# A change to a kernel

A Trainium2 kernel in raw Bass. Each change is traced through the code before it is run; then its result is given, and at the end why.

## The inputs

From the reference program:

~~~python
D_MODEL = 1024
BATCH = 1
SEQ = 1024
DEPTH = 1
DEC_BATCH = 1
DEC_SEQ = 512
PAST_LEN = 128
N_ATT_HEADS = 4
ATT_QK_DIM = 64
ATT_V_DIM = 2 * ATT_QK_DIM
ATT_QK_WIDTH = N_ATT_HEADS * 2 * ATT_QK_DIM
ATT_WIDTH = N_ATT_HEADS * ATT_V_DIM
Q_BLOCK = 128
REL_BUCKETS = 32
REL_MAX_DIST = 128
SSM_D_INNER = D_MODEL
SSM_HEAD_DIM = 64
SSM_HEADS = SSM_D_INNER // SSM_HEAD_DIM
SSM_GROUPS = 2
SSM_HEADS_PER_GROUP = SSM_HEADS // SSM_GROUPS
SSM_STATE = 64
SSM_CONV = 3
SSM_CHUNK = 128
CONV_CH = SSM_D_INNER + 2 * SSM_GROUPS * SSM_STATE
IN_WIDTH = 2 * ATT_QK_WIDTH + ATT_WIDTH + SSM_D_INNER + CONV_CH + 2 * SSM_HEADS
N_EXPERTS = 16
CAPACITY_FACTOR = 2
EXPERT_FF = D_MODEL
PLE_DIM = 256
EPS = 1e-6
kernel_name = 'hybrid_diffattn_ssd_ec_encoder'
~~~

The reference program's inputs, by name, type and shape:

~~~text
x_prompt: float32 [1, 1024, 1024]
x_sample: float32 [1, 512, 1024]
p_prompt: float32 [1, 1, 1024, 256]
p_sample: float32 [1, 1, 512, 256]
rel_bias: float32 [32, 8]
g_mix: float32 [1, 1024]
w_in: float32 [1, 1024, 3872]
conv_w: float32 [1, 3, 1280]
conv_b: float32 [1, 1280]
dt_bias: float32 [1, 2, 16]
a_log: float32 [1, 2, 16]
d_skip: float32 [1, 16]
g_ssm_norm: float32 [1, 1024]
lam_params: float32 [1, 4, 64]
g_subln: float32 [1, 128]
w_att_up: float32 [1, 512, 1024]
w_ssm_up: float32 [1, 1024, 1024]
w_gate: float32 [1, 1024, 2048]
b_gate: float32 [1, 2048]
w_out: float32 [1, 1024, 1024]
g_ffn: float32 [1, 1024]
w_router: float32 [1, 1024, 16]
w_exp_gate: float32 [1, 16, 1024, 1024]
w_exp_up: float32 [1, 16, 1024, 1024]
w_exp_down: float32 [1, 16, 1024, 1024]
w_ple_gate: float32 [1, 1024, 1024]
b_ple_gate: float32 [1, 1024]
w_ple_proj: float32 [1, 256, 1024]
g_final: float32 [1024]
~~~

## The kernel

This version passes the check below. Parts that the changes do not touch are left out, as marked.

~~~python
import math
from contextlib import ExitStack
import concourse.bass as bass
from concourse import mybir
from concourse.alu_op_type import AluOpType as ALU
F32 = mybir.dt.float32
F32R = mybir.dt.float32r
U32 = mybir.dt.uint32
ACT = mybir.ActivationFunctionType
X = mybir.AxisListType.X
P = 128
D = 1024
KT = D // P
T1, T2 = 1024, 512
T = T1 + T2
TT = T // P
TT1 = T1 // P
BLK = 512
NB = T // BLK
HEADS, QK, VD = 4, 64, 128
QKW, VW = HEADS * 2 * QK, HEADS * VD
SH, SP_, SG, SN = 16, 64, 2, 64
XBC = D + 2 * SG * SN
NE, CF = 16, 2
# ... lines 25 to 29 left out
WIN = 256
# ... lines 31 to 33 left out
    def __init__(self, eng, sem, base=0):
        self.eng, self.sem, self.base, self.n = eng, sem, base, 0
# ... lines 36 to 50 left out
    def sem(name):
        used.append(nc.alloc_semaphore(prefix + name))
        return used[-1]
# ... lines 54 to 67 left out
def turn_and_split(nc, rows, gain_row, ident, u_hi, u_lo, w_in, table, one_hot, w_raw, w_hi, w_lo, line):
    W = rows.shape[-1]
    K = W // P
    RING = 4
    WC = w_raw.shape[-1]
# ... lines 73 to 75 left out
        sb = lambda n, s, d=F32: ctx.enter_context(nc.sbuf_tensor("nu_" + n, s, d))
        sem = stage_semaphores(nc, ctx, "nu_")
        gain, idn, eps = sb("gain", [P, W]), sb("idn", [P, P]), sb("eps", [P, 1])
        xt, xn = sb("xt", [P, RING, W]), sb("xn", [P, 2, W])
        ssq, var, root, rstd, fix = (sb(n, [P, 2]) for n in ("ssq", "var", "root", "rstd", "fix"))
# ... lines 81 to 84 left out
        consts_in, set_up, x_in = sem("consts_in"), sem("set_up"), [sem("x_in%d" % r) for r in range(RING)]
# ... lines 86 to 172 left out
def project(nc, u_hi, u_lo, w_in, w_raw, w_hi, w_lo, line, ident, u_hi_d, u_lo_d, qkT_d, v_d, zgT_d, xbcT_d, dt_d, line_d, w_gate, gate_tiles, gw_raw, gw_hi, gw_lo):
    WC, RING = WIN, 6
# ... lines 175 to 193 left out
    with ExitStack() as ctx:
        sb = lambda n, s, d=F32: ctx.enter_context(nc.sbuf_tensor(n, s, d))
        sem = stage_semaphores(nc, ctx, "pj_")
# ... lines 197 to 301 left out
        def _(pe):
            def channels_first(u, s, g):
                pe.wait_ge(w_split, u + 3)
                for j in range(G_CH):
                    m, b = j // NB, j % NB
                    pe.wait_ge(ps_free, g + (j + 1))
                    terms = [(w, v, k) for w, v in ((w_hi, u_hi), (w_lo, u_hi), (w_hi, u_lo)) for k in range(KT)]
# ... lines 309 to 311 left out
            def tokens_first(u, s, g):
                pe.wait_ge(w_split, u + 3)
                for t in range(G_TOK):
                    pe.wait_ge(ps_free, g + (t + 1))
                    terms = [(v, w, k) for v, w in ((u_hi, w_hi), (u_hi, w_lo), (u_lo, w_hi)) for k in range(KT)]
# ... lines 317 to 319 left out
            def steps_of_tokens(u, s, g):
                pe.wait_ge(w_split, u + 3)
                for b in range(NB):
                    pe.wait_ge(ps_free, g + (b + 1))
                    toks = slice(b * BLK, (b + 1) * BLK)
                    terms = [(v, k) for v in (u_hi, u_lo) for k in range(KT)]
# ... lines 326 to 341 left out
def convolve(nc, u_hi, u_lo, w_gate, gate_tiles, w_raw, w_hi, w_lo, xbcT_d, taps_d, ident, xb_d, bcT_d, g_d, dt_d, dt_bias, a_log, tri_d, decay_d, wgt, etot):
# ... lines 343 to 346 left out
    UNITS = [(i, col, blk) for i, col in enumerate(gate_tiles) for blk in range(NB)]
    NG, NTL = len(UNITS), len(gate_tiles)
    LATE = 5
    STEPS = max(XT + LATE, NG)
    NC, H = TT, SH
    SERIES = [1.0 / n for n in (17, 15, 13, 11, 9, 7, 5, 3)]
    PREP = 3 + 5 + len(SERIES) - 1 + 5
    with ExitStack() as ctx:
        sb = lambda n, s, d=F32: ctx.enter_context(nc.sbuf_tensor("cv_" + n, s, d))
        sem = stage_semaphores(nc, ctx, "cv_")
        idn = sb("idn", [P, P])
        raw, mix, gated, nat = sb("raw", [P, 2, T]), sb("mix", [P, 2, T]), sb("gated", [P, 2, T]), sb("nat", [P, 2, TT, P])
        taps = sb("taps", [P, 2, 4])
        gst = sb("gst", [P, 2, BLK])
        tri, ones = sb("tri", [P, 4, P]), sb("ones", [P, P])
        dtb, alog, amp = sb("dtb", [P, 2 * H]), sb("alog", [P, 2 * H]), sb("amp", [P, 2 * H])
        dtr, mag, ex, num, sq, acc, dts, a_, acs, be, rest = (sb(n, [P, NC, 2 * H]) for n in ("dtr", "mag", "ex", "num", "sq", "acc", "dts", "a", "acs", "be", "rest"))
        aT, bTs = sb("aT", [P, 2, 3, P], F32R), sb("bTs", [P, 2, 3, P], F32R)
        ps = ctx.enter_context(nc.psum_tensor("cv_ps", [P, 2, 3 * BLK], F32))
        ps_g = ctx.enter_context(nc.psum_tensor("cv_ps_g", [P, 2, BLK], F32))
        idn_in, landed, step = sem("idn_in"), [sem("landed0"), sem("landed1")], sem("step")
# ... lines 368 to 370 left out
        consts_in, prep, prep_exp, sums_done, be_made = sem("consts_in"), sem("prep"), sem("prep_exp"), sem("sums_done"), sem("be_made")
# ... lines 372 to 494 left out
        def _(pe):
            for n in range(STEPS):
                s = n % 2
                if n < NG:
                    i, _, blk = UNITS[n]
                    toks = slice(blk * BLK, (blk + 1) * BLK)
# ... lines 501 to 504 left out
                    terms = [(w, u, k) for w, u in ((w_hi, u_hi), (w_hi, u_lo), (w_lo, u_hi)) for k in range(KT)]
# ... lines 506 to 544 left out
        def _(sp):
# ... lines 546 to 552 left out
            for n in range(STEPS):
                s = n % 2
                if n < NG:
# ... lines 556 to 559 left out
                    sp.dma_start(g_d[col // KT, col % KT, blk], gst[:, s]).then_inc(g_out[s], 16)
                if n == LATE + 2:
# ... lines 562 to 564 left out
                if 0 <= n - LATE < XT:
                    m = n - LATE
                    sp.wait_ge(copied, m + 1)
                    sp.dma_start(xb_out[:, :, m * P:(m + 1) * P], nat[:, m % 2]).then_inc(nat_out[m % 2], 16)
                    if m == XT - 1:
                        for half in range(2):
                            sp.dma_start(bcT_d[XT - 2 + half], gated[:, half]).then_inc(t_out, 16)
# ... lines 572 to 575 left out
                sp.wait_ge(g_out[s], 16 * (NG // 2))
def attend(nc, qkT_d, v_d, line_d, lam_params, ident, o_d):
    BW = 2 * T1 - P
    UNITS = [(head, g0, b, L) for head in range(HEADS) for g0, L in ((0, T1), (T1, T2)) for b in range(L // P)]
    NU, PER, LATE = len(UNITS), TT, 4
# ... lines 581 to 588 stand in the diff
        idn = sb("idn", [P, P])
        raw = sb("raw", [P, 2, T])
        q_hi, q_lo = sb("q_hi", [P, 2, T], F32R), sb("q_lo", [P, 2, T], F32R)
        k_hi, k_lo = sb("k_hi", [P, 2, T], F32R), sb("k_lo", [P, 2, T], F32R)
        v = sb("v", [P, 2, TT, P])
# ... lines 594 to 597 left out
        o = sb("o", [P, 2, TT, P])
        low, tot = sb("low", [P, 2, 2]), sb("tot", [P, 2, 2])
        inv, ratio = sb("inv", [P, LATE + 2, 2]), sb("ratio", [P, 2])
        lp, lprod, lsum, lexp, ldif, lam = sb("lp", [P, 4, QK]), sb("lprod", [P, 2, QK]), sb("lsum", [P, 2]), sb("lexp", [P, 2]), sb("ldif", [P, 1]), sb("lam", [P, 1])
# ... lines 602 to 610 stand in the diff
        pv_full, o_copied = sem("pv_full"), sem("o_copied")
# ... lines 612 to 660 stand in the diff
                    act.wait_ge(turned, j + 1)
                    if j >= 2:
                        act.wait_ge(pv_full, j - 1)
                    act.activation(aT[:, j % 2, 0:L], ps_t[:, 0:L], ACT.Copy).then_inc(aT_done, 1)
                if k >= LATE:
                    j = k - LATE
                    head, g0, b, L = UNITS[j]
                    act.wait_ge(pv_full, j + 1)
                    if j % PER == 0 and head >= 2:
                        act.wait_ge(o_stored[head % 2], 16 * (head // 2))
                    whole = inv[:, j % (LATE + 2), 0:1]
# ... lines 672 to 691 stand in the diff
                    if k % PER == 0:
                        dve.wait_ge(bias_landed[hs], 32 * (P // REP) * (head // 2 + 1))
                    at = (T1 - P) - b * P
                    if k >= 2:
                        dve.wait_ge(mixed, k - 1)
                    dve.wait_ge(sc_full, k + 1)
                    for m in range(2):
                        dve.tensor_tensor_reduce(S[:, k % 2, m, 0:L], ps_s[:, m, 0:L], bias[:, hs, m, at:at + L], 1.0, 3.0e38, ALU.add, ALU.min, low[:, k % 2, m:m + 1]).then_inc(least, 1)
                if 1 <= k < NU + 1:
# ... lines 701 to 703 left out
                    each = inv[:, j % (LATE + 2)]
                    if j >= LATE + 2:
                        dve.wait_ge(o_copied, j - LATE - 1)
                    dve.reciprocal(each, tot[:, z]).then_inc(inverted, 1)
                    dve.wait_ge(inverted, j + 1)
                    dve.scalar_tensor_tensor(out=ratio[:, z:z + 1], in0=each[:, 1:2], scalar=lam[:], in1=tot[:, z, 0:1], op0=ALU.mult, op1=ALU.mult).then_inc(weighed, 1)
                    if j >= 2:
                        dve.wait_ge(turned, j - 1)
                    dve.wait_ge(weighed, j + 1)
# ... lines 713 to 725 stand in the diff
                        keys = slice(g0 + c * BLK, g0 + (c + 1) * BLK)
                        for i, (q, kk) in enumerate(((q_hi, k_hi), (q_hi, k_lo), (q_lo, k_hi))):
                            for m in range(2):
                                rows = slice(QK * m, QK * (m + 1))
                                last = pe.matmul(ps_s[:, m, c * BLK:(c + 1) * BLK], q[rows, hs, q0:q0 + P], kk[rows, hs, keys], start=i == 0, stop=i == 2)
                    last.then_inc(sc_full, 1)
                if 2 <= k < NU + 2:
# ... lines 733 to 738 stand in the diff
                        last = pe.transpose(ps_t[:, c * P:(c + 1) * P], a[:, j % 2, c * P:(c + 1) * P], idn[:])
                    last.then_inc(turned, 1)
                if k >= 3:
# ... lines 742 to 747 stand in the diff
                        last = pe.matmul(ps_o[:, j % 2, 0:P], aT[:, j % 2, c * P:(c + 1) * P], v[:, head % 2, g0 // P + c], start=c == 0, stop=c == L // P - 1)
                    last.then_inc(pv_full, 1)
def triangles():
# ... lines 751 to 757 stand in the diff
    NG = H * SP_ // SG
    BT, CT = D // P, D // P + 1
    FAR = 1.0e30
    BOTH = 2 * H + 4
    FIRST, LAST = (0, TT1), (TT1 - 1, TT - 1)
    chunk_at = lambda n: NC - 1 - n
    with ExitStack() as ctx:
        sb = lambda n, s, d=F32: ctx.enter_context(nc.sbuf_tensor("sc_" + n, s, d))
        sem = stage_semaphores(nc, ctx, "sc_")
        tri, ones, idn, idr = sb("tri", [P, 4, P]), sb("ones", [P, P]), sb("idn", [P, P]), sb("idr", [P, P], F32R)
        far, pick = sb("far", [P, 2, P], F32R), sb("pick", [P, H])
        dsk = sb("dsk", [P, H])
        x_in = sb("x_in", [P, XR, D + P])
# ... lines 771 to 780 left out
        var = sb("var", [P, NC, P])
        ps = ctx.enter_context(nc.psum_tensor("sc_ps", [P, 8, BLK], F32))
        consts_in, ones_set, far_made, idr_made = sem("consts_in"), sem("ones_set"), sem("far_made"), sem("idr_made")
        picked, laid, bst_in, skip_made, sel_in = sem("picked"), sem("laid"), sem("bst_in"), sem("skip_made"), sem("sel_in")
        x_landed = [sem("x_landed%d" % r) for r in range(XR)]
        spread, st_full, kept, carry_step = sem("spread"), sem("st_full"), sem("kept"), sem("carry_step")
        bc_in, mv_in, z_in = ([sem(n + "0"), sem(n + "1")] for n in ("bc_in", "mv_in", "z_in"))
# ... lines 788 to 794 stand in the diff
        S_STATE, S_EA, S_CB, S_Y = 4, 4, 5, 6
        heads = lambda t: t.rearrange("p (h e) -> p h e", e=SP_)
        flat = lambda t: t.rearrange("p h i -> p (h i)")
        side = lambda d: slice(d * SN, (d + 1) * SN)
        a_hi_d, a_lo_d, b_hi_d, b_lo_d = (decay_d[i] for i in range(4))
        def carry(eng, chain, d, c, to):
            rate = etot[side(d), c, d * H:(d + 1) * H].unsqueeze(2).to_broadcast([SN, H, SP_])
# ... lines 802 to 809 left out
        def _(sp):
            sp.dma_start(x_in[:, 0], xb_d[0][:, 0:D + P]).then_inc(x_landed[0], 16)
            for out, src in ((idn[:], ident), (dsk[:], d_skip.to_broadcast([P, H])), (tri[:], tri_d)):
                sp.dma_start(out, src).then_inc(consts_in, 16)
            for c in range(1, XR):
                sp.dma_start(x_in[:, c], xb_d[c][:, 0:D + P]).then_inc(x_landed[c], 16)
            for a, b in ((0, 2 * H), (BOTH, P)):
                sp.dma_start(sel_raw[a:b], tri_d[0:1, 2].to_broadcast([b - a, P])).then_inc(sel_in, 16)
            for d, (row, side_of) in enumerate(((SN - 1, 1), (SN, 0))):
                at = 2 * H + 2 * d
                sp.dma_start(sel_raw[at:at + 2], tri_d[row:row + 1, side_of].to_broadcast([2, P])).then_inc(sel_in, 16)
            for c in range(XR, NC):
                sp.wait_ge(st_full, c - XR + 1)
                sp.dma_start(x_in[:, c % XR], xb_d[c][:, 0:D + P]).then_inc(x_landed[c % XR], 16)
# ... lines 824 to 829 left out
            for n in range(NC):
                c, s = chunk_at(n), n % 2
                if n >= XR:
                    sp.wait_ge(y_full, 2 * (n - XR) + 2)
                    sp.dma_start(x_in[:, c % XR, 0:D], xb_d[c][:, 0:D]).then_inc(x_landed[c % XR], 16)
                if n >= 2:
                    sp.wait_ge(cb_full, n - 1)
                    sp.wait_ge(scaled, QUADS * (n - 1))
                toks = slice(c * P, (c + 1) * P)
                sp.dma_start(bT[:, s], bcT_d[BT][:, toks].rearrange("(g n) j -> n g j", g=SG)).then_inc(bc_in[s], 16)
                for d in range(2):
                    sp.dma_start(C2[side(d), s], bcT_d[CT][:, toks].rearrange("(g n) i -> n g i", g=SG)).then_inc(bc_in[s], 16)
# ... lines 842 to 848 left out
                if n >= 2:
                    sp.wait_ge(y_read, 2 * (n - 1))
                    before = chunk_at(n - 2)
                    sp.dma_start(yT_d[:, :, before * P:(before + 1) * P], y[:, s]).then_inc(y_out[s], 16)
                sp.dma_start(zg[:, s], zgT_d[:, :, toks]).then_inc(z_in[s], 16)
# ... lines 854 to 863 left out
        def _(dve):
# ... lines 865 to 899 left out
            def scale_c(n, q):
# ... lines 901 to 905 left out
                hs = slice(q * HQ, (q + 1) * HQ)
                dve.tensor_tensor(wide[:, s, hs], ea[:, k % 2], C2[:, s, q // 2].unsqueeze(1).to_broadcast([P, HQ, P]), ALU.mult).then_inc(scaled, 1)
            def decays_times_cb(n, q):
# ... lines 909 to 914 left out
                dve.tensor_tensor(E[:, q], E[:, q], cbs[:, n % 2, q // 2].unsqueeze(1).to_broadcast([P, HQ, P]), ALU.mult).then_inc(m_ready, 1)
            def gate(n, g):
# ... lines 917 to 923 left out
                tiles = slice(g * KT // 2, (g + 1) * KT // 2)
                dve.tensor_tensor(flat(y[:, s, tiles]), ps[:, S_Y + u % 2], flat(zg[:, s, tiles]), ALU.mult).then_inc(y_read, 1)
            def read_squares(n):
                dve.wait_ge(ss_full, n + 1)
                dve.tensor_scalar(var[:, chunk_at(n)], ps[:, S_CB, SG * P:(SG + 1) * P], 1.0 / D, EPS, ALU.mult, ALU.add).then_inc(ss_read, 1)
# ... lines 929 to 946 left out
            read_squares(NC - 2)
            read_squares(NC - 1)
        @block.gpsimd
        def _(pool):
# ... lines 951 to 962 stand in the diff
            act.wait_ge(ones_set, 1)
            act.activation(bst[:].rearrange("p c d j -> p (c d j)"), ones[:, 0:1].to_broadcast([P, NC * 2 * P]), ACT.Copy, scale=0.0).then_inc(zeroed, 1)
            act.activation(mov[:].rearrange("p s i -> p (s i)"), ones[:, 0:1].to_broadcast([P, 2 * H * P]), ACT.Copy, scale=0.0).then_inc(zeroed, 1)
            def lay_rates():
                act.wait_ge(zeroed, 2)
                for d in range(2):
                    at = d * SN + 2 * H
                    act.activation(bst[at:at + 2, :, d], ones[at:at + 2].unsqueeze(1).to_broadcast([2, NC, P]), ACT.Copy)
            def lay_heads(s):
                act.wait_ge(picked, 1)
                for d in range(2):
                    rows = slice(d * SN, d * SN + 2 * H)
                    last = act.activation(mov[rows, s].rearrange("p (h i) -> p h i", i=P), pick[rows].unsqueeze(2).to_broadcast([2 * H, H, P]), ACT.Copy)
                last.then_inc(laid, 1)
            def lay_sides():
                act.wait_ge(consts_in, 48)
                act.activation(idr[:], idn[:], ACT.Copy).then_inc(idr_made, 1)
                act.wait_ge(sel_in, 64)
                act.activation(sel[:], sel_raw[:], ACT.Copy).then_inc(skip_made, 1)
            def scale_skip(h0, h1):
                for h in range(h0, h1):
                    last = act.activation(dskI[:, h], idn[:], ACT.Copy, scale=dsk[:, h:h + 1])
# ... lines 985 to 1001 left out
            def decays(n, q):
# ... lines 1003 to 1012 left out
                if k >= 2:
                    act.wait_ge(scaled, k - 1)
# ... lines 1015 to 1020 left out
            def square(n):
                act.wait_ge(y_read, 2 * n + 2)
                if n >= 2:
                    act.wait_ge(added_up, n - 1)
# ... lines 1025 to 1035 left out
        def _(pe):
# ... lines 1037 to 1057 left out
            def segments(n, q):
# ... lines 1059 to 1065 left out
                for d in range(2):
                    pe.matmul(ps[:, 2 * (k % 2) + d], bst[:, chunk_at(n), d], mov[:, s, cols], start=True, stop=False)
                    pe.matmul(ps[:, 2 * (k % 2) + d], idr[:], far[:, d].unsqueeze(1).to_broadcast([P, HQ, P]), start=False, stop=True).then_inc(seg_full, 1)
# ... lines 1069 to 1071 left out
            def outputs(n, q):
# ... lines 1073 to 1080 left out
                pe.wait_ge(scaled, QUADS * n + q + 1)
# ... lines 1082 to 1091 left out
            def sum_squares(n):
                pe.wait_ge(added_up, n + 1)
# ... lines 1094 to 1106 left out
            for n in range(NC):
                for q in range(QUADS):
# ... lines 1109 to 1112 left out
                        segments(n + 1, q - 2)
                    if q == 0 and n + 1 < NC:
                        c_times_b(n + 1)
                    if q == 2 and n >= 2:
# ... lines 1117 to 1123 stand in the diff
    UNITS = [(i, col, blk) for blk in range(NB) for i, col in enumerate(gate_tiles)]
    NG = len(UNITS)
    w_view = w_gate.rearrange("(k p) c -> p k c", p=P)
    with ExitStack() as ctx:
        sb = lambda n, s, d=F32: ctx.enter_context(nc.sbuf_tensor("no_" + n, s, d))
        sem = stage_semaphores(nc, ctx, "no_")
        gain, idn, eps = sb("gain", [P, VW]), sb("idn", [P, P]), sb("eps", [P, 1])
# ... lines 1131 to 1137 stand in the diff
        ps = ctx.enter_context(nc.psum_tensor("no_ps", [P, 2, K, P], F32))
        ps_g = ctx.enter_context(nc.psum_tensor("no_ps_g", [P, 2, BLK], F32))
        consts_in, set_up, x_in = sem("consts_in"), sem("set_up"), [sem("x_in%d" % r) for r in range(RING)]
        squared, rooted, newton, normed, turned = (sem(n) for n in ("squared", "rooted", "newton", "normed", "turned"))
        hi_done, lo_done, stored = sem("hi_done"), sem("lo_done"), [sem("stored0"), sem("stored1")]
        u_hi_in, u_lo_in = [sem("u_hi_in%d" % b) for b in range(NB)], [sem("u_lo_in%d" % b) for b in range(NB)]
# ... lines 1144 to 1147 left out
        def _(pool):
            pool.dma_start(gain[:].rearrange("p (r c) -> p r c", c=G), gain_row.unsqueeze(1).to_broadcast([P, HEADS, G])).then_inc(consts_in, 16)
            pool.dma_start(idn[:], ident).then_inc(consts_in, 16)
            for n in range(RING):
                pool.dma_start(xt[:, n], o_rows[n]).then_inc(x_in[n], 16)
            for n in range(TT):
                if n + RING < TT:
                    pool.wait_ge(normed, n + 1)
                    pool.dma_start(xt[:, n % RING], o_rows[n + RING]).then_inc(x_in[n % RING], 16)
                pool.wait_ge(lo_done, n + 1)
                for part, out in ((hi, hi_d), (lo, lo_d)):
# ... lines 1159 to 1162 left out
        def _(act):
            def squares(n):
                s, r = n % 2, n % RING
                act.wait_ge(x_in[r], 16 * (n // RING + 1))
# ... lines 1167 to 1172 left out
                act.activation(root[:, s], ssq[:, s], ACT.Sqrt, bias=eps[:, 0:1], scale=1.0 / G).then_inc(rooted, 1)
# ... lines 1174 to 1181 left out
            for n in range(NG):
# ... lines 1183 to 1195 left out
                act.activation(gst[:, s], ps_g[:, s], ACT.Copy).then_inc(g_copied, 1)
        @block.vector
        def _(dve):
# ... lines 1199 to 1212 left out
            def split_lo(t):
                dve.wait_ge(w_hi_done, t + 1)
                dve.tensor_tensor(w_lo[:, t], w_raw[:, t % 2], w_hi[:, t].bitcast(F32), ALU.subtract).then_inc(w_split, 1)
# ... lines 1216 to 1222 left out
            for n in range(TT):
                dve.wait_ge(hi_done, n + 1)
                dve.tensor_tensor(lo[:, n % 2], ps[:, n % 2], hi[:, n % 2].bitcast(F32), ALU.subtract).then_inc(lo_done, 1)
# ... lines 1226 to 1230 left out
        def _(pe):
            def turn(n):
# ... lines 1233 to 1236 left out
                for k in range(K):
                    last = pe.transpose(ps[:, s, k], xn[:, s, k * P:(k + 1) * P], idn[:])
                last.then_inc(turned, 1)
            pe.wait_ge(consts_in, 32)
            for n in range(AHEAD):
# ... lines 1242 to 1259 stand in the diff
        @block.sync
        def _(sp):
            def load_w(t):
                if t >= 2:
                    sp.wait_ge(w_split, t - 1)
                col = gate_tiles[t] * P
# ... lines 1266 to 1274 stand in the diff
                if n + 2 < NTL:
                    load_w(n + 2)
                sp.wait_ge(g_copied, n + 1)
                sp.dma_start(g_d[col // KT, col % KT, blk], gst[:, n % 2]).then_inc(g_out[n % 2], 16)
# ... lines 1279 to 1282 left out
def merge_branches(nc, g_d, o_hi_d, o_lo_d, yT_d, var_d, g_ssm_norm, w_att_up, w_ssm_up, b_gate, m_hi_d, m_lo_d, o_hi, o_lo, y_hi, y_lo, y_raw, w_out):
    KO = VW // P
    KW = KO + KT
    M = D // P
    UNITS = [(blk, tile) for blk in range(NB) for tile in range(M)]
    NU = len(UNITS)
    SLOTS = 4
    TURNS = {2: (0, 1), 3: (2,), 4: (3,), 5: (4,), 6: (5,), 7: (6, 7)}
    with ExitStack() as ctx:
        sb = lambda n, s, d=F32: ctx.enter_context(nc.sbuf_tensor("mg_" + n, s, d))
        sem = stage_semaphores(nc, ctx, "mg_")
        w_raw = sb("w_raw", [P, 2, KW, P])
        w_hi, w_lo = sb("w_hi", [P, 2, KW, P], F32R), sb("w_lo", [P, 2, KW, P], F32R)
        bg = sb("bg", [P, M, 2])
        rstd, gain = sb("rstd", [P, T]), sb("gain", [P, KT])
        var = y_raw[:].rearrange("p k t -> p (k t)")[:, 0:T]
# ... lines 1299 to 1303 left out
        y_landed, consts_in, y_hi_done, y_lo_done = sem("y_landed"), sem("consts_in"), sem("y_hi_done"), sem("y_lo_done")
# ... lines 1305 to 1307 left out
        gated, scaled, multiplied, summed, hi_done, lo_done = (sem(n) for n in ("gated", "scaled", "multiplied", "summed", "hi_done", "lo_done"))
# ... lines 1309 to 1313 left out
        def _(sp):
            for n, (blk, tile) in enumerate(UNITS):
# ... lines 1316 to 1323 left out
                sp.dma_start(g_raw[:, s], g_d[:, tile, blk].rearrange("j p t -> p j t")).then_inc(g_landed[s], 16)
        @block.gpsimd
        def _(pool):
            def load_o(blk):
                toks = slice(blk * BLK, (blk + 1) * BLK)
                for part, src in ((o_hi, o_hi_d), (o_lo, o_lo_d)):
                    pool.dma_start(part[:, :, toks].bitcast(F32), src[:, :, toks]).then_inc(o_landed[blk], 16)
            def load_y(blk):
                pool.dma_start(y_raw[:], yT_d[:, :, blk * BLK:(blk + 1) * BLK]).then_inc(y_landed, 16)
# ... lines 1333 to 1457 left out
        def _(pe):
            for n, (blk, tile) in enumerate(UNITS):
                s = n % 2
                toks = slice(blk * BLK, (blk + 1) * BLK)
# ... lines 1462 to 1466 left out
                terms = [(w, v, k) for w, v in ((w_hi, o_hi), (w_hi, o_lo), (w_lo, o_hi)) for k in range(KO)]
# ... lines 1468 to 1471 left out
                terms = [(w, v, k) for w, v in ((w_hi, y_hi), (w_lo, y_hi), (w_hi, y_lo)) for k in range(KT)]
# ... lines 1473 to 1479 left out
def project_out(nc, m_hi_d, m_lo_d, x, w_out, w_raw, m_slots, w_hi, w_lo, g_ffn, w_router, ident, logits, h_d, u2_d):
    HB = D // BLK
    with ExitStack() as ctx:
        sb = lambda n, s, d=F32: ctx.enter_context(nc.sbuf_tensor("ou_" + n, s, d))
        sem = stage_semaphores(nc, ctx, "ou_")
        idn, gain, wr = sb("idn", [P, P]), sb("gain", [P, D]), sb("wr", [P, KT, NE])
# ... lines 1486 to 1489 left out
        ssq, var, root, rstd, fix = (sb(n, [P, 2]) for n in ("ssq", "var", "root", "rstd", "fix"))
# ... lines 1491 to 1493 left out
        consts_in, w_in, set_up, w_hi_done, w_split = sem("consts_in"), [sem("w_in0"), sem("w_in1")], sem("set_up"), sem("w_hi_done"), sem("w_split")
        m_in, x_in, stored = [sem("m_in0"), sem("m_in1")], [sem("x_in0"), sem("x_in1")], [sem("stored0"), sem("stored1")]
# ... lines 1496 to 1629 left out
def choose_tokens(nc, logits, token_ids, slot_numbers, ident, index, gate, pT, w_ple_proj, ple_d, w_ple_gate, wg_hi, wg_lo0):
# ... lines 1631 to 1634 left out
    KP, HB = PLE // P, D // BLK
    HALVES = [(t, c) for t in range(TT) for c in range(HB)]
    with ExitStack() as ctx:
        sb = lambda n, s, d=F32: ctx.enter_context(nc.sbuf_tensor("ch_" + n, s, d))
        sem = stage_semaphores(nc, ctx, "ch_")
        idn, ids, slots = sb("idn", [P, P]), sb("ids", [P, TT]), sb("slots", [P, P])
# ... lines 1641 to 1648 left out
        w_hi, w_lo = sb("w_hi", [P, KP, D], F32R), sb("w_lo", [P, KP, D], F32R)
# ... lines 1650 to 1655 left out
        consts_in, step, exped, turned, place_turned = (sem(n) for n in ("consts_in", "step", "exped", "turned", "place_turned"))
# ... lines 1657 to 1801 left out
def run_experts(nc, u2_d, index, gate, w_exp_gate, w_exp_up, w_exp_down, ident, h_d):
    WC, RAW, CUT, AHEAD = 256, 4, 4, 3
    Q, MG = D // WC, WC // P
    PAIRS = Q // 2
    UNITS = 3 * Q
# ... lines 1807 to 1809 left out
    with ExitStack() as ctx:
        sb = lambda n, s, d=F32: ctx.enter_context(nc.sbuf_tensor("ex_" + n, s, d))
        sem = stage_semaphores(nc, ctx, "ex_")
        idn = sb("idn", [P, P])
        w_raw = sb("w_raw", [P, RAW, KT, WC])
        w_hi, w_lo = sb("w_hi", [P, CUT // 2, KT, 2, WC], F32R), sb("w_lo", [P, CUT // 2, KT, 2, WC], F32R)
# ... lines 1816 to 1975 left out
        def _(pe):
# ... lines 1977 to 1987 left out
            with pe.Fori(0, NE) as e:
                for j in range(UNITS):
# ... lines 1990 to 1992 left out
                    if j < 2 * Q:
                        pe.wait_ge(w_split, UNITS * e + (j + 1 + RAW))
                        pe.wait_ge(summed, 2 * Q * e + (j + 1))
                        for m in range(MG):
                            cols = slice(m * P, (m + 1) * P)
                            terms = [(w_hi, 2, 0)] + [(w_lo, 1, k) for k in range(KT)] + [(w_hi, 2, k) for k in range(1, KT)]
# ... lines 1999 to 2021 left out
def embed_and_norm(nc, h_d, ple_d, w_hi, w_lo0, w_ple_gate, b_ple_gate, g_final, ident, y_tiles):
    HB = D // BLK
    RING, ROWS = 4, 3
    with ExitStack() as ctx:
        sb = lambda n, s, d=F32: ctx.enter_context(nc.sbuf_tensor("fi_" + n, s, d))
        sem = stage_semaphores(nc, ctx, "fi_")
        idn, bias, gain = sb("idn", [P, P]), sb("bias", [P, D]), sb("gain", [P, D])
# ... lines 2029 to 2033 left out
        var, root, rstd, fix = (sb(n, [P, 2]) for n in ("var", "root", "rstd", "fix"))
        ps_g = ctx.enter_context(nc.psum_tensor("fi_ps_g", [P, 2, HB, BLK], F32))
        ps_t = ctx.enter_context(nc.psum_tensor("fi_ps_t", [P, 2, KT, P], F32))
        idn_in, consts_in, w1_in, w1_split = sem("idn_in"), sem("consts_in"), sem("w1_in"), sem("w1_split")
# ... lines 2038 to 2155 left out
        def _(pe):
# ... lines 2157 to 2163 left out
            def product(n, c):
# ... lines 2165 to 2170 left out
                terms = [(v, w, k) for v, w in ((a_hi, w_hi), (a_lo, w_hi), (a_hi, (w_lo0, w_lo1)[c])) for k in range(KT)]
# ... lines 2172 to 2182 left out
def encoder_layer(nc, x, p, table, g_mix, w_in, taps, dt_bias, a_log, d_skip, g_ssm_norm, lam_params, g_subln, w_att_up, w_ssm_up, w_gate, b_gate, w_out, g_ffn, w_router, w_exp_gate, w_exp_up, w_exp_down, w_ple_gate, b_ple_gate, w_ple_proj, g_final, ident, tri, one_hot, token_ids, slot_numbers, y_prompt, y_sample):
    dram = lambda name, *shape: nc.dram_tensor(name, shape, F32).ap()
    tiles = lambda d: d.rearrange("(i p) c -> i p c", p=P)
    u_hi, u_lo = dram("u_hi_d", P, KT, T), dram("u_lo_d", P, KT, T)
    qkT, v, zgT, xbcT, dt = dram("qkT_d", 2 * QKW, T), dram("v_d", T, VW), dram("zgT_d", P, KT, T), dram("xbcT_d", XBC, T), dram("dt_d", T, 2 * SH)
    xb, bcT = dram("xb_d", T, XBC), dram("bcT_d", XBC // P, P, T)
    line, o = dram("line_d", 2 * HEADS, REP, LINE), dram("o_d", T, VW)
    o_hi, o_lo = dram("o_hi_d", P, VW // P, T), dram("o_lo_d", P, VW // P, T)
    yT, var = dram("yT_d", P, KT, T), dram("var_d", P, T)
    m_hi, m_lo = dram("m_hi_d", P, KT, T), dram("m_lo_d", P, KT, T)
    h, u2 = dram("h_d", T, D), dram("u2_d", T, D)
    decay = dram("decay_d", 4, TT, 2 * SH, P)
    g = dram("g_d", 2, KT, NB, P, BLK)
    ple = dram("ple_d", T, D)
    with nc.sbuf_tensor("wgt", [P, TT, 2 * SH], F32) as wgt, nc.sbuf_tensor("etot", [P, TT, 2 * SH], F32) as etot:
        with nc.sbuf_tensor("u_hi", [P, KT, T], F32R) as u_hi_now, nc.sbuf_tensor("u_lo", [P, KT, T], F32R) as u_lo_now:
            near = [c for c in range(2 * KT) if c % KT < KT // 2]
            with ExitStack() as gate_weights:
                keep = lambda stack, n, s, d=F32: stack.enter_context(nc.sbuf_tensor(n, s, d))
                gw_raw = keep(gate_weights, "gw_raw", [P, 2, KT, P])
                gw_hi, gw_lo = keep(gate_weights, "gw_hi", [P, 2, KT, P], F32R), keep(gate_weights, "gw_lo", [P, 2, KT, P], F32R)
                with ExitStack() as in_weights:
                    w_raw = keep(in_weights, "w_raw", [P, 2, KT, WIN])
                    w_hi, w_lo = keep(in_weights, "w_hi", [P, 2, KT, WIN], F32R), keep(in_weights, "w_lo", [P, 2, KT, WIN], F32R)
                    bias_line = gw_raw[0:2 * HEADS].rearrange("p s k c -> p (s k c)")
                    turn_and_split(nc, x, g_mix, ident, u_hi_now, u_lo_now, w_in, table, one_hot, w_raw, w_hi, w_lo, bias_line)
# ... lines 2209 to 2216 stand in the diff
        with ExitStack() as held:
            keep = lambda n, s, d: held.enter_context(nc.sbuf_tensor(n, s, d))
            turned = keep("o_hi", [P, VW // P, T], F32R), keep("o_lo", [P, VW // P, T], F32R)
            halves = keep("half_hi", [P, 2, KT, BLK], F32R), keep("half_lo", [P, 2, KT, BLK], F32R)
            half_raw = keep("half_raw", [P, KT, BLK], F32)
            merge_branches(nc, g, o_hi, o_lo, yT, var, g_ssm_norm, w_att_up, w_ssm_up, b_gate, m_hi, m_lo, *turned, *halves, half_raw, w_out)
            project_out(nc, m_hi, m_lo, x, w_out, half_raw, turned[1], *halves, g_ffn, w_router, ident, logits, tiles(h), tiles(u2))
        with nc.sbuf_tensor("wg_hi", [P, KT, D], F32R) as wg_hi, nc.sbuf_tensor("wg_lo0", [P, KT, BLK], F32R) as wg_lo0:
            choose_tokens(nc, logits, token_ids, slot_numbers, ident, index, gate, p, w_ple_proj, tiles(ple), w_ple_gate, wg_hi, wg_lo0)
            run_experts(nc, u2, index, gate, w_exp_gate, w_exp_up, w_exp_down, ident, h)
            embed_and_norm(nc, tiles(h), tiles(ple), wg_hi, wg_lo0, w_ple_gate, b_ple_gate, g_final, ident, y_tiles)
def kernel(**inputs):
# ... lines 2229 to 2235 left out
    taps = np.concatenate([layer("conv_w"), layer("conv_b")]).T.reshape(XBC // P, P, 4)
# ... lines 2237 to 2257 left out
~~~

## The check

Each version is built for the chip and then run in the instruction-level simulator with its race detector on. The run must end, and the outputs must be finite and agree with the reference within bounds. A version can fail by a data race, a semaphore race, a deadlock, NaN or inf, wrong values, a read of memory that it has not written, or a refusal by the build. The simulator fills memory that was never written with NaN and refuses most reads of bytes that still belong to an earlier tile.

## Change 1, to the kernel above

~~~diff
--- before.py
+++ after.py
@@ -581,8 +581,7 @@
     STEPS = NU + LATE
     v_in = v_d.rearrange("(i p) c -> p i c", p=P)
     o_out = o_d.rearrange("(i p) c -> p i c", p=P)
-    split_at = {0: 0}
-    split_at.update({PER * (head - 1) + LATE: head for head in range(1, HEADS)})
+    split_at = {PER * (head - 1) + LATE: head for head in range(1, HEADS)}
     with ExitStack() as ctx:
         sb = lambda n, s, d=F32: ctx.enter_context(nc.sbuf_tensor("at_" + n, s, d))
         sem = stage_semaphores(nc, ctx, "at_")
@@ -602,9 +601,9 @@
         ps_s = ctx.enter_context(nc.psum_tensor("at_ps_s", [P, 2, T1], F32))
         ps_t = ctx.enter_context(nc.psum_tensor("at_ps_t", [P, T1], F32))
         ps_o = ctx.enter_context(nc.psum_tensor("at_ps_o", [P, 2, BLK], F32))
-        consts_in, lam_step, lam_exp = sem("consts_in"), sem("lam_step"), sem("lam_exp")
-        landed, bias_landed, o_stored = sem("landed"), [sem("bias0"), sem("bias1")], [sem("o_stored0"), sem("o_stored1")]
-        hi_split, lo_split = sem("hi_split"), sem("lo_split")
+        consts_in, lam_in, lam_step, lam_exp = sem("consts_in"), sem("lam_in"), sem("lam_step"), sem("lam_exp")
+        qk_landed, v_landed, bias_landed, o_stored = sem("qk_landed"), [sem("v_landed0"), sem("v_landed1")], [sem("bias0"), sem("bias1")], [sem("o_stored0"), sem("o_stored1")]
+        hi_split, lo_split, scaled = sem("hi_split"), sem("lo_split"), sem("scaled")
         sc_full, least, exped = sem("sc_full"), sem("least"), sem("exped")
         inverted, weighed, mixed = sem("inverted"), sem("weighed"), sem("mixed")
         turned, aT_done = sem("turned"), sem("aT_done")
@@ -612,49 +611,65 @@
         block = ctx.enter_context(nc.Block())
         @block.sync
         def _(sp):
-            sp.dma_start(idn[:], ident).then_inc(consts_in, 16)
-            sp.dma_start(lp[:], lam_params.to_broadcast([P, 4, QK])).then_inc(consts_in, 16)
             for head in range(HEADS):
                 hs = head % 2
                 if head:
-                    sp.wait_ge(lo_split, head)
-                sp.dma_start(raw[:, 0], qkT_d[head]).then_inc(landed, 16)
-                sp.dma_start(raw[:, 1], qkT_d[HEADS + head]).then_inc(landed, 16)
-                if head >= 2:
-                    sp.wait_ge(pv_full, PER * (head - 1))
-                sp.dma_start(v[:, hs], v_in[:, :, head * VD:(head + 1) * VD]).then_inc(landed, 16)
+                    sp.wait_ge(lo_split, 2 * head)
+                sp.dma_start(raw[:, 0], qkT_d[head]).then_inc(qk_landed, 16)
+                sp.dma_start(raw[:, 1], qkT_d[HEADS + head]).then_inc(qk_landed, 16)
+                if head == 0:
+                    sp.dma_start(lp[:], lam_params.to_broadcast([P, 4, QK])).then_inc(lam_in, 16)
+                    sp.wait_ge(qk_landed, 32)
                 if head >= 2:
                     sp.wait_ge(mixed, PER * (head - 1))
                 for m in range(2):
                     for r in range(0, P, REP):
                         toeplitz = bass.AP(line_d.tensor, (2 * head + m) * REP * LINE + P - 1 - r, [[LINE - 1, REP], [1, BW]])
                         sp.dma_start(bias[r:r + REP, hs, m], toeplitz).then_inc(bias_landed[hs], 16)
+                if head == 0:
+                    sp.dma_start(idn[:], ident).then_inc(consts_in, 16)
+                if head >= 2:
+                    sp.wait_ge(pv_full, PER * (head - 1))
+                sp.dma_start(v[:, hs], v_in[:, :, head * VD:(head + 1) * VD]).then_inc(v_landed[hs], 16)
         @block.gpsimd
         def _(pool):
             for head in range(HEADS):
+                if head + 1 < HEADS:
+                    s = (head + 1) % 2
+                    pool.wait_ge(hi_split, 2 * (head + 1) + 1)
+                    pool.tensor_scalar(raw[:, 0], raw[:, 0], -QK ** -0.5, None, ALU.mult).then_inc(scaled, 1)
+                    pool.wait_ge(scaled, head + 1)
+                    pool.tensor_tensor(q_lo[:, s], raw[:, 0], q_hi[:, s].bitcast(F32), ALU.subtract).then_inc(lo_split, 1)
+                    pool.wait_ge(hi_split, 2 * (head + 1) + 2)
+                    pool.tensor_tensor(k_lo[:, s], raw[:, 1], k_hi[:, s].bitcast(F32), ALU.subtract).then_inc(lo_split, 1)
                 pool.wait_ge(o_copied, PER * (head + 1))
                 pool.dma_start(o_out[:, :, head * P:(head + 1) * P], o[:, head % 2]).then_inc(o_stored[head % 2], 16)
             for done in o_stored:
                 pool.wait_ge(done, 16 * HEADS // 2)
         @block.scalar
         def _(act):
+            def q_split(head):
+                act.wait_ge(qk_landed, 32 * (head + 1))
+                if head >= 2:
+                    act.wait_ge(pv_full, PER * (head - 1))
+                act.activation(q_hi[:, head % 2], raw[:, 0], ACT.Copy, scale=-QK ** -0.5).then_inc(hi_split, 1)
+            def k_split(head):
+                act.activation(k_hi[:, head % 2], raw[:, 1], ACT.Copy).then_inc(hi_split, 1)
             act.preload_act_table(ACT.Exp)
+            q_split(0)
+            k_split(0)
             act.wait_ge(lam_step, 2)
             act.activation(lexp[:], lsum[:], ACT.Exp).then_inc(lam_exp, 1)
             for k in range(STEPS):
-                if k in split_at:
-                    head = split_at[k]
-                    act.wait_ge(landed, 48 * (head + 1))
-                    if head >= 2:
-                        act.wait_ge(pv_full, PER * (head - 1))
-                    hs = head % 2
-                    act.activation(q_hi[:, hs], raw[:, 0], ACT.Copy, scale=-QK ** -0.5)
-                    act.activation(k_hi[:, hs], raw[:, 1], ACT.Copy).then_inc(hi_split, 1)
                 if k < NU:
                     L = UNITS[k][3]
                     for m in range(2):
                         act.wait_ge(least, 2 * k + m + 1)
                         act.activation(S[:, k % 2, m, 0:L], S[:, k % 2, m, 0:L], ACT.Exp, bias=low[:, k % 2, m:m + 1], scale=-1.0, accum_out=tot[:, k % 2, m:m + 1]).then_inc(exped, 1)
+                if k in split_at:
+                    q_split(split_at[k])
+                if k - 1 in split_at:
+                    k_split(split_at[k - 1])
                 if 2 <= k < NU + 2:
                     j = k - 2
                     L = UNITS[j][3]
@@ -672,20 +687,22 @@
                     act.activation(o[:, head % 2, g0 // P + b], ps_o[:, j % 2, 0:P], ACT.Copy, scale=whole).then_inc(o_copied, 1)
         @block.vector
         def _(dve):
-            dve.wait_ge(consts_in, 32)
+            def q_rest(head):
+                dve.wait_ge(hi_split, 2 * head + 1)
+                dve.scalar_tensor_tensor(out=q_lo[:, head % 2], in0=raw[:, 0], scalar=-QK ** -0.5, in1=q_hi[:, head % 2].bitcast(F32), op0=ALU.mult, op1=ALU.subtract).then_inc(lo_split, 1)
+            def k_rest(head):
+                dve.wait_ge(hi_split, 2 * head + 2)
+                dve.tensor_tensor(k_lo[:, head % 2], raw[:, 1], k_hi[:, head % 2].bitcast(F32), ALU.subtract).then_inc(lo_split, 1)
+            dve.wait_ge(lam_in, 16)
             lams = Chain(dve, lam_step)
             lams.step(dve.tensor_tensor(lprod[:], lp[:, 0::2], lp[:, 1::2], ALU.mult))
             lams.step(dve.tensor_reduce(lsum[:], lprod[:], X, ALU.add))
+            q_rest(0)
+            k_rest(0)
             dve.wait_ge(lam_exp, 1)
             lams.step(dve.tensor_tensor(ldif[:], lexp[:, 0:1], lexp[:, 1:2], ALU.subtract))
             lams.step(dve.tensor_scalar(lam[:], ldif[:], -1.0, -LAM_INIT, ALU.mult, ALU.add))
             for k in range(NU + 1):
-                if k in split_at:
-                    head = split_at[k]
-                    hs = head % 2
-                    dve.wait_ge(hi_split, head + 1)
-                    dve.scalar_tensor_tensor(out=q_lo[:, hs], in0=raw[:, 0], scalar=-QK ** -0.5, in1=q_hi[:, hs].bitcast(F32), op0=ALU.mult, op1=ALU.subtract)
-                    dve.tensor_tensor(k_lo[:, hs], raw[:, 1], k_hi[:, hs].bitcast(F32), ALU.subtract).then_inc(lo_split, 1)
                 if k < NU:
                     head, g0, b, L = UNITS[k]
                     hs = head % 2
@@ -713,13 +730,12 @@
                     dve.scalar_tensor_tensor(out=a[:, z, 0:L], in0=S[:, z, 1, 0:L], scalar=ratio[:, z:z + 1], in1=S[:, z, 0, 0:L], op0=ALU.mult, op1=ALU.add).then_inc(mixed, 1)
         @block.tensor
         def _(pe):
-            pe.wait_ge(consts_in, 32)
             for k in range(NU + 3):
                 if k < NU:
                     head, g0, b, L = UNITS[k]
                     hs, q0 = head % 2, g0 + b * P
                     if k % PER == 0:
-                        pe.wait_ge(lo_split, head + 1)
+                        pe.wait_ge(lo_split, 2 * (head + 1))
                     if k:
                         pe.wait_ge(least, 2 * k)
                     for c in range(L // BLK):
@@ -733,6 +749,8 @@
                     j = k - 2
                     L = UNITS[j][3]
                     pe.wait_ge(mixed, j + 1)
+                    if j == 0:
+                        pe.wait_ge(consts_in, 16)
                     if j:
                         pe.wait_ge(aT_done, j)
                     for c in range(L // P):
@@ -742,6 +760,8 @@
                     j = k - 3
                     head, g0, b, L = UNITS[j]
                     pe.wait_ge(aT_done, j + 1)
+                    if j % PER == 0:
+                        pe.wait_ge(v_landed[head % 2], 16 * (head // 2 + 1))
                     if j >= 2:
                         pe.wait_ge(o_copied, j - 1)
                     for c in range(L // P):
@@ -751,7 +771,7 @@
     import numpy as np
     r, c = np.arange(P)[:, None], np.arange(P)[None, :]
     return np.stack([r <= c, r >= c, r > c, r < c], axis=1).astype(np.float32)
-def scan_ssm(nc, xb_d, bcT_d, wgt, etot, zgT_d, d_skip, tri_d, ident, decay_d, yT_d, var_d):
+def scan_ssm(nc, xb_d, bcT_d, wgt, etot, zgT_d, d_skip, tri_d, ident, decay_d, yT_d, var_d, u_hi_d, u_first):
     NC, H, HQ, HG = TT, SH, 4, SH // SG
     QUADS = H // HQ
     XR = 4
@@ -788,7 +808,7 @@
         cb_full, cb_copied, scaled = sem("cb_full"), sem("cb_copied"), sem("scaled")
         seg_full, exped, added, m_ready, y_full = sem("seg_full"), sem("exped"), sem("added"), sem("m_ready"), sem("y_full")
         y_read, y_out, squared, ss_full, ss_read = sem("y_read"), [sem("y_out0"), sem("y_out1")], sem("squared"), sem("ss_full"), sem("ss_read")
-        added_up = sem("added_up")
+        added_up, u_in = sem("added_up"), sem("u_in")
         tree = sem("tree")
         var_out, zeroed = sem("var_out"), sem("zeroed")
         block = ctx.enter_context(nc.Block())
@@ -951,12 +971,15 @@
             t = Chain(pool, tree)
             for n in range(NC):
                 pool.wait_ge(squared, n + 1)
+                if n == 2:
+                    pool.dma_start(u_first[:].bitcast(F32), u_hi_d[:, :, 0:BLK]).then_inc(u_in, 16)
                 t.step(pool.tensor_tensor(y24[:], y2[:, n % 2, 0:4], y2[:, n % 2, 4:8], ALU.add))
                 t.step(pool.tensor_tensor(y22[:], y24[:, 0:2], y24[:, 2:4], ALU.add))
                 if n >= 2:
                     pool.wait_ge(ss_full, n - 1)
                 pool.tensor_tensor(y2s[:, n % 2], y22[:, 0], y22[:, 1], ALU.add).then_inc(added_up, 1)
                 pool.wait_ge(added_up, n + 1)
+            pool.wait_ge(u_in, 16)
         @block.scalar
         def _(act):
             act.preload_act_table(ACT.Exp)
@@ -1117,7 +1140,7 @@
                         sum_squares(n - 2)
             sum_squares(NC - 2)
             sum_squares(NC - 1)
-def turn_attention(nc, o_rows, gain_row, ident, hi_d, lo_d, u_hi_d, u_lo_d, w_gate, gate_tiles, g_d):
+def turn_attention(nc, o_rows, gain_row, ident, hi_d, lo_d, u_first, u_hi_d, u_lo_d, w_gate, gate_tiles, g_d):
     G, RING, AHEAD = VD, 4, 2
     K = VW // P
     NTL = len(gate_tiles)
@@ -1131,7 +1154,8 @@
         xt, xn = sb("xt", [P, RING, VW]), sb("xn", [P, 2, VW])
         ssq, var, root, rstd, fix = (sb(n, [P, 2, HEADS]) for n in ("ssq", "var", "root", "rstd", "fix"))
         hi, lo = sb("hi", [P, 2, K, P], F32R), sb("lo", [P, 2, K, P], F32R)
-        u_hi, u_lo = sb("u_hi", [P, KT, T], F32R), sb("u_lo", [P, KT, T], F32R)
+        u_rest, u_lo = sb("u_rest", [P, KT, T - BLK], F32R), sb("u_lo", [P, KT, T], F32R)
+        of_block = lambda u, k, blk: u_first[:, k] if u is u_rest and blk == 0 else u[:, k, (blk - (u is u_rest)) * BLK:(blk + (u is not u_rest)) * BLK]
         w_raw = sb("w_raw", [P, 2, KT, P])
         w_hi, w_lo = sb("w_hi", [P, NTL, KT, P], F32R), sb("w_lo", [P, NTL, KT, P], F32R)
         gst = sb("gst", [P, 2, BLK])
@@ -1242,18 +1266,18 @@
                 turn(n)
             for n, (i, _, blk) in enumerate(UNITS):
                 s = n % 2
-                toks = slice(blk * BLK, (blk + 1) * BLK)
                 pe.wait_ge(w_hi_done, i + 1)
-                pe.wait_ge(u_hi_in[blk], 16)
+                if blk:
+                    pe.wait_ge(u_hi_in[blk], 16)
                 if n >= 2:
                     pe.wait_ge(g_copied, n - 1)
-                terms = [(w, u, k) for w, u in ((w_hi, u_hi), (w_lo, u_hi), (w_hi, u_lo)) for k in range(KT)]
+                terms = [(w, u, k) for w, u in ((w_hi, u_rest), (w_lo, u_rest), (w_hi, u_lo)) for k in range(KT)]
                 for j, (w, u, k) in enumerate(terms):
                     if j == KT:
                         pe.wait_ge(w_split, i + 1)
                     if j == 2 * KT:
                         pe.wait_ge(u_lo_in[blk], 16)
-                    last = pe.matmul(ps_g[:, s], w[:, i, k], u[:, k, toks], start=j == 0, stop=j == len(terms) - 1)
+                    last = pe.matmul(ps_g[:, s], w[:, i, k], of_block(u, k, blk), start=j == 0, stop=j == len(terms) - 1)
                 last.then_inc(g_full, 1)
                 if n + AHEAD < TT:
                     turn(n + AHEAD)
@@ -1266,9 +1290,11 @@
                 sp.dma_start(w_raw[:, t % 2], w_view[:, :, col:col + P]).then_inc(w_landed[t % 2], 16)
             def load_u(blk):
                 toks = slice(blk * BLK, (blk + 1) * BLK)
-                sp.dma_start(u_hi[:, :, toks].bitcast(F32), u_hi_d[:, :, toks]).then_inc(u_hi_in[blk], 16)
+                if blk:
+                    sp.dma_start(u_rest[:, :, (blk - 1) * BLK:blk * BLK].bitcast(F32), u_hi_d[:, :, toks]).then_inc(u_hi_in[blk], 16)
                 sp.dma_start(u_lo[:, :, toks].bitcast(F32), u_lo_d[:, :, toks]).then_inc(u_lo_in[blk], 16)
             load_w(0)
+            sp.wait_ge(x_in[0], 16)
             load_u(0)
             load_w(1)
             for n, (i, col, blk) in enumerate(UNITS):
@@ -2209,8 +2235,9 @@
                     project(nc, u_hi_now, u_lo_now, w_in, w_raw, w_hi, w_lo, bias_line, ident, u_hi, u_lo, qkT, v, zgT, xbcT, dt, line, w_gate, near, gw_raw, gw_hi, gw_lo)
                 convolve(nc, u_hi_now, u_lo_now, w_gate, near, gw_raw, gw_hi, gw_lo, tiles(xbcT), taps, ident, xb, bcT, g, dt, dt_bias, a_log, tri, decay, wgt, etot)
         attend(nc, tiles(qkT), v, line, lam_params, ident, o)
-        scan_ssm(nc, tiles(xb), bcT, wgt, etot, zgT, d_skip, tri, ident, decay, yT, var)
-    turn_attention(nc, tiles(o), g_subln, ident, o_hi, o_lo, u_hi, u_lo, w_gate, [c for c in range(2 * KT) if c % KT >= KT // 2], g)
+        with nc.sbuf_tensor("u_first", [P, KT, BLK], F32R) as u_first:
+            scan_ssm(nc, tiles(xb), bcT, wgt, etot, zgT, d_skip, tri, ident, decay, yT, var, u_hi, u_first)
+            turn_attention(nc, tiles(o), g_subln, ident, o_hi, o_lo, u_first, u_hi, u_lo, w_gate, [c for c in range(2 * KT) if c % KT >= KT // 2], g)
     tiles_of = lambda d: d.rearrange("b (i p) c -> (b i) p c", p=P)
     y_tiles = [tiles_of(y_prompt)[i] for i in range(TT1)] + [tiles_of(y_sample)[i] for i in range(TT - TT1)]
     with nc.sbuf_tensor("logits", [P, TT, NE], F32) as logits, nc.sbuf_tensor("index", [P, NE + 1, 2], U32) as index, nc.sbuf_tensor("gate", [P, NE + 1, 2], F32) as gate:
~~~

### Trace

1. The diff, in order.
   - attend: `split_at` loses head 0.
   - Semaphores: `landed` becomes `qk_landed` and `v_landed[2]`; `lam_in` and `scaled` are new.
   - SP: loads reordered. `raw` waits `lo_split` 2*head, v goes last, and head 0 gains a wait and moves `lp`/`idn`.
   - Pool: makes `q_lo`, `k_lo` of heads 1 to 3, scaling `raw[:, 0]` in place.
   - ACT: `q_split`/`k_split`, each incrementing `hi_split`, placed after the exps, k one step later.
   - DVE: `q_rest(0)`, `k_rest(0)` only.
   - PE: waits rebased; new waits on `consts_in` and `v_landed`.
   - scan_ssm: Pool DMA of `u_hi_d` block 0 into `u_first` at n == 2, with `u_in`.
   - turn_attention: `u_hi` becomes `u_first` plus `u_rest`, `of_block` selects; SP waits `x_in[0]`.
   - encoder_layer: `u_first` spans both stages, and turn_attention now lies inside the `wgt`/`etot` scope.

2. `raw`, head 0. SP issues two DMAs, giving `qk_landed` 32. ACT `q_split(0)` waits 32 and gives `hi_split` 1, then `k_split(0)` gives 2. DVE waits 1 for q and 2 for k, giving `lo_split` 1 and 2. SP overwrites `raw` for head 1 after `lo_split` 2. Both halves have then been read by ACT (through `hi_split`) and by DVE.

3. `raw`, heads 1 to 3. With PER = 12 and LATE = 4, `split_at` is {4: 1, 16: 2, 28: 3}. At k = 4 ACT waits `qk_landed` 64 and gives `hi_split` 3; at k = 5 it gives 4. Pool iteration 0 waits `2 * (head + 1) + 1` = 3, so ACT has finished reading `raw[:, 0]` before the in-place scale. It then waits `scaled` 1, subtracts, waits 4, and subtracts k, bringing `lo_split` to 4. Iteration 2 waits 7 and 8 and ends at 8. Iteration 3 has no head 4. SP reloads head 2 after 4 and head 3 after 6. The scale is -0.125, a power of two, so rounding `raw` after the multiply loses nothing against the fused DVE form.

4. Can two incrementers of `lo_split` satisfy one wait? DVE gives 1 and 2. Pool's 3 needs `hi_split` 3, hence `qk_landed` 64, hence SP past its wait on 2. PE's wait on 2 at k = 0 precedes the scores that raise `least` to 10, which ACT needs in step 4 before `q_split(1)`. PE's wait on 4 at k = 12 precedes `hi_split` 5 at ACT step 16 likewise. The order of increments is fixed, so this closes.

5. Slot reuse of `q_hi`, `k_hi`, `q_lo`, `k_lo`. Head 2 writes slot 0 at ACT step 16 after `act.wait_ge(pv_full, PER * (head - 1))` = 12. PE completes matmuls in program order, by the Trainium skill's TensorE page, so all score matmuls of units 0 to 11 are done. Pool inherits this through `hi_split`. The lo tiles are covered.

6. Does the new Pool work make a cycle? Pool iteration h waits `hi_split` for head h+1, given at ACT steps 12h+4 and 12h+5. Its previous wait was `o_copied` 12h, given at the end of ACT step 12h+3, before them. PE needs the lo halves only at k = 12(h+1). The `o` DMA of head h follows `o_copied` 12(h+1), and ACT needs that store only for head h+2. SP for head 2 waits `mixed` 12 and `pv_full` 12 before fetching raw for head 3, needed at ACT step 28. For head 3 it waits 24 and 24. Neither needs anything later than itself. No cycle.

7. Removed waits. DVE's `consts_in` covered `lp`; `lam_in` 16 now does. PE used `idn` first in the transpose at j = 0, which waits `consts_in` 16. `v` is read at j = 0, 12, 24, 36 after `v_landed` slot values 16, 16, 32, 32. The loads for heads 2 and 3 follow `pv_full` 12 and 24, after both the reads of the old slot and PE's earlier wait on it. Bias loads keep `mixed`, and their count per head is still 2 * P/REP DMAs. The lam chain: ACT's wait `lam_step` 2 now follows its splits, while DVE produces both steps before `q_rest(0)`. No inversion.

8. Operands on Pool: `raw`, `q_hi`, `q_lo`, `k_hi`, `k_lo` are all SBUF; none is PSUM. Each Pool core works on its own 16 partitions, and the dependent pair is separated by a `scaled` wait anyway.

9. `u_first` in scan. It is written by a Pool DMA after `squared` 3, and Pool ends with `wait_ge(u_in, 16)`. `u_hi_d` comes from project, two stages earlier. Its reader is PE in the next stage, without a wait. Stage ends already carry `wgt` and `etot` between stages in SBUF, and Pool cannot leave scan before the data lands. The same [P, KT, BLK] fp32 shape is loaded on Pool into `y_raw` in merge. scan grows by 16 KiB; its total cannot be formed, since lines 771 to 780 are absent.

10. Space in turn_attention, KiB per partition: gain 2, idn 0.5, xt 8, xn 4, hi and lo 8, u_rest 32, u_lo 48, u_first 16, w_raw 8, w_hi and w_lo 64, gst 4. That is 194.5. `wgt` and `etot`, 1.5 each, give 197.5, plus under 0.3 of small tiles. The limit is about 208, so the enlarged scope fits.

11. `of_block`. u_rest, blk 0: `u_first[:, k]`, 512 columns. u_rest, blk 1: 0:512; blk 2: 512:1024, the end of u_rest. u_lo, blk 0, 1, 2: 0:512, 512:1024, 1024:1536. `load_u` writes u_rest at `(blk - 1) * BLK`, which matches. PE skips `u_hi_in[0]`, which no DMA now raises, and waits 1 and 2 as before.

12. `sp.wait_ge(x_in[0], 16)`. Pool raises x_in[0] to 16 for row 0, and to 32 for row 4 after `normed` 1. SP is not ordered against the second increment. Can the wait pass without row 0 landed? Row 4's DMA is issued only after row 0 was normed, which needed its full 16, so the increments do not mix and 16 always means row 0. SP reads nothing of `xt`; the wait only paces loads. Pool's first four x loads depend on nothing from SP, so no hang. A strict detector objecting to the unordered later increment remains a small risk.

13. Weighing: the riskiest access is Pool's in-place scale of `raw[:, 0]` while ACT also reads it, closed by `pool.wait_ge(hi_split, 2 * (head + 1) + 1)`. Residual risks are the unseen scan space total and the second waiter on `x_in[0]`. No fault was established; the forecast is that the version passes.

Verdict before the run: it passes the check (chance of passing: 80 in 100).

### Result

The version passed the check.

## Why change 1 passed

A near version failed with a semaphore race:

~~~text
SemaphoreRace: PE (I-5534) waits for semaphore $105 at_v_landed >= 16, which can be met by SP (I-4350) (incremented it to 16) and also by SP (I-4362) (incremented it to 32): on hardware the wait may pass after either.
~~~

From that version to this one:

~~~diff
--- before.py
+++ after.py
@@ -603,5 +603,5 @@
         ps_o = ctx.enter_context(nc.psum_tensor("at_ps_o", [P, 2, BLK], F32))
         consts_in, lam_in, lam_step, lam_exp = sem("consts_in"), sem("lam_in"), sem("lam_step"), sem("lam_exp")
-        qk_landed, v_landed, bias_landed, o_stored = sem("qk_landed"), sem("v_landed"), [sem("bias0"), sem("bias1")], [sem("o_stored0"), sem("o_stored1")]
+        qk_landed, v_landed, bias_landed, o_stored = sem("qk_landed"), [sem("v_landed0"), sem("v_landed1")], [sem("bias0"), sem("bias1")], [sem("o_stored0"), sem("o_stored1")]
         hi_split, lo_split, scaled = sem("hi_split"), sem("lo_split"), sem("scaled")
         sc_full, least, exped = sem("sc_full"), sem("least"), sem("exped")
@@ -631,5 +631,5 @@
                 if head >= 2:
                     sp.wait_ge(pv_full, PER * (head - 1))
-                sp.dma_start(v[:, hs], v_in[:, :, head * VD:(head + 1) * VD]).then_inc(v_landed, 16)
+                sp.dma_start(v[:, hs], v_in[:, :, head * VD:(head + 1) * VD]).then_inc(v_landed[hs], 16)
         @block.gpsimd
         def _(pool):
@@ -762,5 +762,5 @@
                     pe.wait_ge(aT_done, j + 1)
                     if j % PER == 0:
-                        pe.wait_ge(v_landed, 16 * (head + 1))
+                        pe.wait_ge(v_landed[head % 2], 16 * (head // 2 + 1))
                     if j >= 2:
                         pe.wait_ge(o_copied, j - 1)
~~~

The easiest break was the split of the old `landed` count. PE now waits for `v` alone at `if j % PER == 0`, while SP runs ahead. Head 1's `v` load sits behind `sp.wait_ge(lo_split, 2 * head)` and no `pv_full` wait, so nothing orders it after head 0's `v` has landed or after PE's first wait.

In the near version both loads raised one `v_landed`. The message says PE's wait for 16 could be met by I-4350 (to 16) or I-4362 (to 32), by their values the loads of heads 0 and 1. The Trainium skill's DMA page gives the reason: each engine's completion adds 1, so two DMAs in flight can together make 16 before the first has fully landed. PE could then read part of `v[:, 0]` too early (not run on a chip).

Here `.then_inc(v_landed[hs], 16)` gives each slot its own count. Slot 0 is raised again only by head 2, after `sp.wait_ge(pv_full, PER * (head - 1))` = 12. Slot 1 is raised again only by head 3, after 24. PE reaches those counts past its waits at j = 0 and j = 12. The deciding rule comes from the message and that page.

The trace in hindsight. The forecast was right. Step 7 decided it: it gave the per-slot values 16, 16, 32, 32 and placed the reloads after `pv_full` 12 and 24, "after both the reads of the old slot and PE's earlier wait on it". Step 13 then named the in-place scale as riskiest, not this wait.

Step 9 is false in "`u_hi_d` comes from project, two stages earlier": `project` runs three calls before `scan_ssm`, with `convolve` and `attend` between. The conclusion stands.

The scan total in step 9 rested on left-out lines; the pass shows that it fits. Step 12's doubt about `x_in[0]` is settled for the checker: row 4's load follows `normed` 1, which needs row 0 landed. Head 1's `v` load had no such gate.

To carry over. When a change splits one DMA count into several, check for each wait whether every DMA on that semaphore that the wait does not count is issued after the wait, or after the DMAs that it counts have landed. If neither holds, as with head 1's `v` load, give each in-flight slot its own semaphore, or add a gate so that one of them holds.
